# A change to a kernel

A Trainium2 kernel in raw Bass. Each change is traced through the code before it is run; then its result is given, and at the end why.

## The inputs

From the reference program:

~~~python
D_MODEL = 1024
BATCH = 1
SEQ = 512
DEPTH = 2
CHUNK = 64
N_MIXERS = 2
N_RWKV = (DEPTH + 1) // 2
N_MLSTM = DEPTH // 2
EPS = 1e-6
NEG = -1e30
RW_HEAD = 64
RW_HEADS = D_MODEL // RW_HEAD
LORA_W = 64
LORA_A = 64
LORA_G = 160
RW_SEGS = (D_MODEL, LORA_W, D_MODEL, D_MODEL, LORA_A, LORA_G)
RW_IN = sum(RW_SEGS)
GN_EPS = 64e-5
ML_HEADS = 8
ML_QK = D_MODEL // 2 // ML_HEADS
ML_V = D_MODEL // ML_HEADS
ML_QKW = 2 * ML_HEADS * ML_QK
ML_VW = ML_HEADS * ML_V
ML_IN = ML_QKW + 2 * ML_VW + 2 * ML_HEADS
CONV_W = 4
GATE_CAP = 15.0
D_FF = -(-(8 * D_MODEL) // (3 * 256)) * 256
N_RET_LAYERS = (DEPTH + 1) // 2
N_MLA_LAYERS = DEPTH // 2
ROPE_BASE = 10000.0
NORM_EPS = 1e-6
RET_HEADS = 4
RET_QK_DIM = D_MODEL // RET_HEADS
RET_V_DIM = 2 * RET_QK_DIM
RET_WIDTH = RET_HEADS * RET_V_DIM
RET_CHUNK = 128
MLA_HEADS = 16
MLA_NOPE = 128
MLA_ROPE = 64
MLA_V = 128
Q_LORA = 3 * D_MODEL // 4
KV_LORA = D_MODEL // 4
MLA_WIDTH = MLA_HEADS * MLA_V
Q_BLOCK = 128
PLE_DIM = 256
def setup_inputs(seed=0):
    out = dict(first_inputs(seed))
    for name, value in second_inputs(seed + 1).items():
        if name != "x":
            out[name + "_2"] = value
    return out
def setup_inputs(seed=0):
    import zlib
    import numpy as np
    out = dict(_drawn_inputs(seed))
    spreads = {}
    factors = {'rw_w2': 8.0,
     'rw_a0': 7.294,
     'rw_k_k': 6.302,
     'rw_k_a': 4.843,
     'rw_gn_w': 5.672,
     'rw_gn_b': 7.45,
     'ml_conv_b': 8.0,
     'ml_b_i': 23.401,
     'ml_hn_w': 4.421,
     'post_norm_g_2': 2.753,
     'ret_gn_g_2': 3.352,
     'mla_q_norm_g_2': 5.86,
     'mla_kv_norm_g_2': 3.603}
    for name, (base, spread) in spreads.items():
        noise = np.random.default_rng([zlib.crc32(name.encode()), seed]).standard_normal(out[name].shape)
        drawn = base * np.exp(spread * noise) if base else spread * noise
        out[name] = __import__('jax').numpy.asarray(drawn.astype(out[name].dtype))
    for name, factor in factors.items():
        out[name] = (out[name] * factor).astype(out[name].dtype)
    return out
~~~

## The kernel

This version passes the check below. Parts that the changes do not touch are left out, as marked.

~~~python
from contextlib import ExitStack
import numpy as np
import concourse.bass as bass
from concourse import mybir
F32 = mybir.dt.float32
F32R = mybir.dt.float32r
I32 = mybir.dt.int32
ALU = mybir.AluOpType
ACT = mybir.ActivationFunctionType
AX_X = mybir.AxisListType.X
P = 128
T = 512
D = 1024
KD = D // P
# ... lines 15 to 18 left out
SLOT = 2048
# ... lines 20 to 25 left out
MLA_HEADS, NOPE, ROPE, Q_LORA, KV_LORA, PLE = 16, 128, 64, 768, 256, 256
# ... lines 27 to 41 left out
        self.sem, self.n = sem, 0
# ... lines 43 to 60 left out
class Chip:
# ... lines 62 to 76 left out
        self.ones = self.keep("ones", [P, P])
        self.ident = self.keep("ident", [P, P])
# ... lines 79 to 86 left out
        self.bank = [ctx.enter_context(nc.psum_tensor(f"bank{n}", [P, 512], F32)) for n in range(8)]
        self.w_full = [self.sem(f"w_full{s}") for s in range(SLOTS)]
        self.pair_free = [self.sem(f"pair_free{s}") for s in range(2)]
        self.gemm_done = self.sem("gemm_done")
# ... lines 91 to 103 left out
    def tally(self, name):
        if name not in self.tallies:
            self.tallies[name] = Tally(self.sem(name))
        return self.tallies[name]
# ... lines 108 to 144 left out
    def keep_warm(self, pe, n, bank=7):
# ... lines 146 to 151 left out
    def wait_pair(self, pe, u, i=0):
        pe.wait_ge(self.pair_free[u % 2], 2 * (u // 2) + 4 * i)
    def pair(self, u):
        return self.bank[2 * (u % 2)], self.bank[2 * (u % 2) + 1]
    def wait_tile(self, eng, b, j, i=0):
        eng.wait_ge(self.gemm_done, 2 * b + j + 1 + 8 * i)
    def pe_features(self, pe, b0, u0, n, kt, rhs, before=None, split=None):
        cols = 2 * P
        def split_body(i, s):
            split.wait(pe, b0 + s, i)
            self.wait_pair(pe, u0 + s, i)
            parts = split.parts(b0 + s, kt, cols)
            for j in range(2):
                for k in range(kt):
                    if before and s == 0 and j == 0:
                        before(k)
                    mm = three(pe, self.pair(u0 + s)[j][:, :], parts, k, slice(j * P, (j + 1) * P), rhs(k),
                               k == 0, k == kt - 1)
                mm.then_inc(self.gemm_done, 1)
        if split:
            return by_four(pe, n, split_body)
        def body(i, s):
            self.wait_block(pe, b0 + s, i)
            self.wait_pair(pe, u0 + s, i)
            w = self.ring[:, (b0 + s) % SLOTS, 0:kt * cols].rearrange("p (k n) -> p k n", k=kt)
            for j in range(2):
                for k in range(kt):
                    if before and s == 0 and j == 0:
                        before(k)
                    mm = pe.matmul(self.pair(u0 + s)[j][:, :], w[:, k, j * P:(j + 1) * P], rhs(k),
                                   start=(k == 0), stop=(k == kt - 1))
                mm.then_inc(self.gemm_done, 1)
        by_four(pe, n, body)
    def pe_first(self, pe, b, u, kt, rhs, rounded, rest, split):
# ... lines 186 to 188 left out
        tiles = [(self.pair(u)[j][:, :], slice(j * P, (j + 1) * P)) for j in range(2)]
# ... lines 190 to 200 left out
    def pe_tokens(self, pe, b0, u0, n, kt, lhs, before=None, split=None, between=None):
        cols = 2 * P
        def split_body(i, s):
# ... lines 204 to 206 left out
            for j in range(2):
                for half in range(2):
                    tok = slice((2 * j + half) * P, (2 * j + half + 1) * P)
# ... lines 210 to 221 left out
        def body(i, s):
# ... lines 223 to 225 left out
            for j in range(2):
                for half in range(2):
                    for k in range(kt):
                        if before and s == 0 and j == 0 and half == 0:
                            before(k)
                        tok = (2 * j + half) * P
# ... lines 232 to 236 left out
    def pe_long(self, pe, b0, u0, tiles, halves, kt, rhs, before=None, split=None):
# ... lines 238 to 267 left out
def three(pe, out, parts, k, cols, moving, start, stop):
    (w_high, w_low), (x_high, x_low) = parts, moving
    pe.matmul(out, w_high[:, k, cols], x_high, start=start, stop=False)
    pe.matmul(out, w_high[:, k, cols], x_low, start=False, stop=False)
    return pe.matmul(out, w_low[:, k, cols], x_high, start=False, stop=stop)
class Split:
    def __init__(self, chip, b0, n, offset=None):
# ... lines 275 to 278 left out
    def high(self, act, b, i=0, cols=SLOT, behind=None):
        self.c.wait_block(act, b, i)
        if behind is not None:
            act.wait_ge(self.c.gemm_done, 2 * (behind + 1))
        elif b - self.b0 >= 2 or self.prefetched or not isinstance(i, int):
            act.wait_ge(self.c.gemm_done, 2 * (b - 1) + 8 * i)
        act.activation(self.high_buf[:, b % 2, 0:cols], self.c.ring[:, b % SLOTS, 0:cols], ACT.Copy)\
           .then_inc(self.rounded.sem, 1)
# ... lines 287 to 289 left out
    def low(self, pool, b, i=0, cols=SLOT):
        pool.wait_ge(self.rounded.sem, self.rounded.of(self.place(b)) + 4 * i)
        pool.tensor_tensor(self.c.ring_low[:, b % SLOTS, 0:cols], self.c.ring[:, b % SLOTS, 0:cols],
                           self.high_buf[:, b % 2, 0:cols].bitcast(F32), ALU.subtract).then_inc(self.rest.sem, 1)
    def wait(self, pe, b, i=0):
        pe.wait_ge(self.rest.sem, self.rest.of(self.place(b)) + 4 * i)
    def parts(self, b, kt, cols):
        return [a[:, 0:kt * cols].rearrange("p (k n) -> p k n", k=kt)
# ... lines 298 to 305 stand in the diff
        self.gain, self.shift, self.bank = gain, shift, chip.bank[bank]
        self.rstd = rstd if rstd is not None else chip.keep("rstd", [P, T])
        self.steps = {}
        own = 0 if rooted else 1
        for name, k in (("squared", own * tiles), ("mean_square", own), ("root", own), ("rstd_ready", own),
                        ("scaled", tiles if shift or high else 0), ("rounded", tiles if high else 0), ("normed", tiles)):
# ... lines 312 to 320 left out
    def square(self, act, ready=None):
        for k in range(self.tiles):
            if ready:
                ready(k)
            act.activation(self.sq(k), self.src(k), ACT.Square).then_inc(self.squared[0], 1)
    def root_and_round(self, act, each=None):
        if not self.rooted:
            act.wait_ge(self.mean_square[0], self.mean_square[1] + 1)
            act.activation(self.rstd[:, :], self.bank[:, :], ACT.Sqrt, bias=self.c.eps[:, :],
                           scale=1.0 / (self.tiles * P)).then_inc(self.root[0], 1)
# ... lines 331 to 342 left out
    def tensor(self, pe):
        for k in range(self.tiles):
            pe.wait_ge(self.squared[0], self.squared[1] + k + 1)
# ... lines 346 to 351 stand in the diff
            dve.reciprocal(self.rstd[:, :], self.rstd[:, :]).then_inc(self.rstd_ready[0], 1)
            dve.wait_ge(self.rstd_ready[0], self.rstd_ready[1] + 1)
        sem = self.scaled[0] if self.shift or self.high else self.normed[0]
        def rest(k):
            dve.wait_ge(self.rounded[0], self.rounded[1] + k + 1)
            high = self.high(k).bitcast(F32)
            if self.shift:
                dve.scalar_tensor_tensor(out=self.low(k), in0=self.dst(k), scalar=self.shift(k), in1=high,
                                         op0=ALU.add, op1=ALU.subtract).then_inc(self.normed[0], 1)
            else:
                dve.tensor_tensor(self.low(k), self.dst(k), high, ALU.subtract).then_inc(self.normed[0], 1)
# ... lines 363 to 372 left out
    def wait(self, eng, k):
        eng.wait_ge(self.normed[0], self.normed[1] + k + 1)
    def wait_high(self, eng, k):
        eng.wait_ge(self.rounded[0], self.rounded[1] + k + 1)
class Step:
    def __init__(self, chip, name, results, tally=None):
        tally = tally or chip.step_tally()
        self.name, self.sem, self.base = name, tally.sem, tally.take(results)
    def of(self, k):
        return self.base + k + 1
class Load:
    def __init__(self, chip):
        tally = chip.load_tally()
        self.sem = tally.sem
# ... lines 387 to 389 left out
        self.split, self.b0, self.norm = split, b0, norm
        split.prefetched = True
        chip.entries[chip.phase] = self
class Tail:
    def __init__(self, chip, offset, u):
        self.c, self.u, self.phase = chip, u, chip.phase
        self.sq = chip.over("tail_squares", [P, 2, T], F32, offset)
        self.acc = chip.over("tail_sum", [P, T], F32, offset + 8 * T)
        self.cols = chip.over("tail_cols", [P, T // P], F32, offset + 12 * T)
        self.root_table = chip.over("root_table", [P, 1], F32, offset + 12 * T + 32)
        self.rstd = chip.bank[5]
        self.squared, self.added = Step(chip, "tail_squared", KD), Step(chip, "tail_added", KD - 2)
        self.mean, self.root, self.inverse, self.spread = (Step(chip, "tail_" + n, 1)
                                                           for n in ("mean", "root", "inverse", "spread"))
        chip.tail = self
# ... lines 405 to 420 left out
    def add(self, dve, n):
        dve.wait_ge(self.squared.sem, self.squared.of(n))
        if n >= 2:
            dve.wait_ge(self.added.sem, self.added.of(n - 2))
        dve.tensor_tensor(self.acc[:, :], self.acc[:, :], self.sq[:, n % 2, :], ALU.add).then_inc(self.added.sem, 1)
    def tensor(self, pe):
        c, tok = self.c, lambda j: slice(j * P, (j + 1) * P)
        pe.wait_ge(self.added.sem, self.added.of(KD - 3))
        for j in range(T // P):
            pe.matmul(c.bank[4][:, j:j + 1], self.acc[:, tok(j)], c.ones[:, 0:1], start=(j == 0), stop=False)
        c.keep_warm(pe, 1)
        pe.wait_ge(self.squared.sem, self.squared.of(KD - 1))
        for j in range(T // P):
            mm = pe.matmul(c.bank[4][:, j:j + 1], self.sq[:, (KD - 1) % 2, tok(j)], c.ones[:, 0:1],
                           start=False, stop=(j == T // P - 1))
        mm.then_inc(self.mean.sem, 1)
        c.keep_warm(pe, 2)
        pe.wait_ge(self.inverse.sem, self.inverse.of(0))
        for j in range(T // P):
            mm = pe.matmul(c.bank[5][:, tok(j)], self.cols[:, j:j + 1].to_broadcast([P, P]), c.ident[:, :],
                           start=True, stop=True)
        mm.then_inc(self.spread.sem, 1)
        c.keep_warm(pe, 8)
# ... lines 444 to 469 left out
        self.split, self.b0, self.gain, self.high, self.low = split, b0, gain, high, low
        self.rounded, self.rest = (Step(chip, name, KD, chip.tally(f"{name}{chip.phase % 2}"))
                                   for name in ("entry_rounded", "entry_rest"))
        split.prefetched = True
        chip.entries[chip.phase] = self
    def parts(self, k):
        return self.high(k), self.low(k)
    def wait(self, pe, k):
        pe.wait_ge(self.rest.sem, self.rest.of(k))
# ... lines 479 to 485 left out
        self.sq = chip.over("tail_squares", [P, n, 2, T], F32, offset + 4 * n * T)
        self.squared, self.added = Step(chip, "tail_squared", n * KD), Step(chip, "tail_added", n * (KD - 2))
        self.mean = Step(chip, "tail_mean", n)
        chip.tail = self
# ... lines 490 to 492 left out
        nxt, S = self.next(), len(self.scales)
# ... lines 494 to 501 left out
        nxt, S = self.next(), len(self.scales)
# ... lines 503 to 514 left out
        S = len(self.scales)
# ... lines 516 to 521 left out
    def tensor(self, pe):
        pass
# ... lines 524 to 548 left out
MIX_ROW = {"r": 0, "w": 1, "k": 2, "v": 3, "a": 4, "g": 5}
# ... lines 550 to 560 left out
        chip.floor = chip.top
# ... lines 562 to 570 left out
def sum_heads(chip, pe, out, n, products, cols=slice(0, T)):
# ... lines 572 to 577 left out
        mm = pe.matmul(out[h * HEAD:(h + 1) * HEAD, :], chip.ident[g, col + h:col + h + 1].to_broadcast([32, HEAD]),
                       rows[g, :], start=True, stop=True)
# ... lines 580 to 598 left out
    for here, old in ((two[:, :, 0:4:3, :], f.kb), (two[:, :, 1:3, :], f.k)):
# ... lines 600 to 621 left out
def rwkv_project(chip):
    chip.limit = SBUF
# ... lines 624 to 658 left out
    b_r, b_k = chip.take_blocks(2), chip.take_blocks(4)
    b_wa, b_g, b_l, b_v = (chip.take_blocks(n) for n in (1, 1, 1, 4))
    u_r, u_k, u_wa, u_g, u_l, u_v = (chip.take_groups(n) for n in (4, 4, 1, 1, KD, 4))
    split = Split(chip, b_r, 6, offset=f.cum_offset)
# ... lines 663 to 667 left out
    squared, total_of, mean, root, inverse, spread_root = (Step(chip, "rw_norm", n) for n in (KD, KD - 1, 1, 1, 1, 1))
    unit, shift_mm, shift = Step(chip, "rw_unit", KD), Step(chip, "rw_shift_mm", 4), Step(chip, "rw_shift", 4)
    summed, scale, normed = Step(chip, "rw_summed", 8), Step(chip, "rw_scale", 4), Step(chip, "rw_normed", KD)
    part, mixed = Step(chip, "rw_part", 6 * KD), Step(chip, "rw_mixed", 6 * KD)
    x_rounded, x_rest = Step(chip, "rw_mix_rounded", 3 * KD), Step(chip, "rw_mix_rest", 3 * KD)
    first_done, low = Step(chip, "rw_first_done", 4), Step(chip, "rw_low", 2)
# ... lines 674 to 678 left out
    first, zeroed = Step(chip, "rw_first", 1), Step(chip, "rw_zeroed", 1)
# ... lines 680 to 686 left out
    def tensor(pe):
# ... lines 688 to 706 left out
        def tok(j):
            return slice(j * P, (j + 1) * P)
# ... lines 709 to 723 left out
        parts = [[a[:, n, :].rearrange("p (k n) -> p k n", k=KD) for a in (w_first_high, w_first_low)]
                 for n in range(2)]
        def first(k, n):
# ... lines 727 to 801 left out
    def scalar(act):
# ... lines 803 to 826 left out
        def mix(s, k):
            act.wait_ge(normed.sem, normed.of(k))
            row = MIX_ROW[s] * KD + k
# ... lines 830 to 921 left out
    def vector(dve):
# ... lines 923 to 942 left out
        def mix(s, k):
            row = MIX_ROW[s] * KD + k
# ... lines 945 to 1050 left out
            sp.dma_start(w_first[:, n, :], chip.io["first"][n]).then_inc(w_in[n].sem, 16)
        for i in range(4):
            chip.load(sp, b_sh + i)
            sp.dma_start(scales[i // 2][:, i % 2, :], chip.io["first"][2 + i]).then_inc(scale_in[i].sem, 16)
# ... lines 1055 to 1068 left out
    def __init__(self, chip, name, per, pairs=KD, named=False):
        self.per = per
        self.step = Step(chip, "ch_" + name, per * pairs, chip.tally("ch_" + name) if named else None)
        self.sem = self.step.sem
    def wait(self, eng, p, k=None):
        eng.wait_ge(self.sem, self.step.of(p * self.per + (self.per - 1 if k is None else k)))
def rwkv_chunks(chip):
# ... lines 1076 to 1080 left out
    chip.top = chip.x_offset
# ... lines 1082 to 1084 left out
    chip.top = low_top
# ... lines 1086 to 1097 left out
    chip.top = f.e_offset + 4 * NC_ * (2 * CHUNK + 1)
# ... lines 1099 to 1103 left out
    f.sq = chip.over("sq", [P, KD, T], F32, chip.x_offset)
# ... lines 1105 to 1108 left out
    chip.entries[chip.phase] = f
# ... lines 1110 to 1126 left out
    US = 2 * (NC_ - 1)
    gs_mm, os_mm = per("state_mm", 1, US - 2), per("state_out_mm", 1, US)
    base, grew, state = per("state_base", 1, US - 2), per("state_grew", 1, US - 2), per("state", 1, US)
    os_out, summed, late = per("state_out", 1, US - 4), per("state_summed", 1, US - 2), per("state_late", 1, 4)
    f.sq_done = per("state_square", 1, NC_ - 1)
    b_g = chip.take_blocks(1)
# ... lines 1133 to 1173 left out
    def tensor(pe):
# ... lines 1175 to 1286 left out
        def turned(n):
# ... lines 1288 to 1897 left out
    chip.limit = SBUF - 8 * SLOT
    f = chip.rwkv
    rows = chip.keep("gn_rows", [P, T])
# ... lines 1901 to 1938 left out
        parts = [[a[:, :].rearrange("p (k n) -> p k n", k=KD)
                  for a in (chip.w_high[:, (b_o + s) % 2, :], chip.ring_low[:, (b_o + s) % SLOTS, :])] for s in range(2)]
# ... lines 1941 to 1966 left out
        for n, cols in enumerate(halves):
# ... lines 1968 to 1988 left out
        for n, cols in enumerate(halves):
# ... lines 1990 to 2028 left out
    chip.floor = chip.base_floor
    return tensor, scalar, vector, gpsimd, sync
def residual(chip, dve, b0, u0, gain, tail, second_half=None):
# ... lines 2032 to 2051 left out
        self.summed, self.joined = Step(chip, "seven_summed", 4 * n), Step(chip, "seven_joined", 2 * n)
# ... lines 2053 to 2109 left out
    def low(self, dve, d, i):
        dve.wait_ge(self.summed.sem, self.summed.of(4 * d + (2 if i in (self.A11, self.S1) else 3)))
        dve.wait_ge(self.rounded.sem, self.rounded.of(7 * d + i))
        dve.tensor_tensor(self.place(d, i, 1), self.place(d, i, 0), self.high_place(d, i).bitcast(F32), ALU.subtract)\
           .then_inc(self.rest.sem, 1)
    def high(self, act, d, i):
        if i in (self.A11, self.A12):
            self.c.wait_block(act, self.blocks[d])
        elif i == self.A22:
            self.c.wait_block(act, self.blocks[d] + 1)
        else:
            n = {self.S1: 0, self.S2: 1, self.S3: 2, self.S4: 3}[i]
            act.wait_ge(self.summed.sem, self.summed.of(4 * d + n))
        if i < self.S3 and self.behind[d] is not None:
            act.wait_ge(self.c.gemm_done, 2 * (self.behind[d] + i // 2) + 2)
        elif d:
            self.wait_done(act, d - 1, i)
        act.activation(self.high_place(d, i), self.place(d, i, 0), ACT.Copy).then_inc(self.rounded.sem, 1)
# ... lines 2128 to 2148 left out
        w_high, w_low, bank = self.high_place(d, i), self.place(d, i, 1), self.bank(d, name)
# ... lines 2150 to 2161 left out
    def tensor(self, pe, d, free_a, free_d, ready):
        free_a()
        ready(self.A11)
        self.product(pe, d, self.A11, "a", True)
        free_d()
        ready(self.S1)
        self.product(pe, d, self.S1, "d", True)
        pe.wait_ge(self.seeded.sem, self.seeded.of(3 * d))
        ready(self.S2)
        self.product(pe, d, self.S2, "b", False)
        ready(self.A12)
        self.product(pe, d, self.A12, "a", False)
        pe.wait_ge(self.seeded.sem, self.seeded.of(3 * d + 2))
        ready(self.S3)
        self.product(pe, d, self.S3, "c", False)
        ready(self.S4)
        self.product(pe, d, self.S4, "b", False)
        pe.wait_ge(self.joined.sem, self.joined.of(2 * d))
        ready(self.A22)
        self.product(pe, d, self.A22, "c", False)
# ... lines 2182 to 2225 left out
    def high(self, act, n):
        act.wait_ge(self.made.sem, self.made.of(n))
        if n == 3:
            self.freed(act)
        act.activation(self.x(n, "high"), self.x(n, "raw"), ACT.Copy).then_inc(self.rounded.sem, 1)
    def low(self, dve, n):
        dve.wait_ge(self.rounded.sem, self.rounded.of(n))
        if n < 2:
            dve.wait_ge(self.made.sem, self.made.of(2 * n + 1))
        if n == 3:
            self.freed(dve)
        dve.tensor_tensor(self.x(n, "low"), self.x(n, "raw"), self.x(n, "high").bitcast(F32), ALU.subtract)\
           .then_inc(self.rest.sem, 1)
# ... lines 2239 to 2267 left out
    first = Split(chip, b0, 2)
# ... lines 2269 to 2289 left out
    rows = [(chip.io["gains"][layer, 1, n // 4][:, n % 4, :], m + 40 + n) for n in range(KD)]
# ... lines 2291 to 2293 left out
    here = [chip.tally(f"ada_here{s}") for s in range(2)]
# ... lines 2295 to 2316 left out
        def parts(k):
            return h_high[:, k, :], h_low[:, k, :]
# ... lines 2319 to 2358 left out
        def high(d, half):
            act.wait_ge(product.sem, product.of(2 + 2 * d + half))
            act.activation(hidden_place(hid_high, d, half), product_of(half), ACT.Copy).then_inc(rounded.sem, 1)
# ... lines 2362 to 2460 left out
        def low(d, half):
            dve.wait_ge(rounded.sem, rounded.of(2 + 2 * d + half))
            dve.tensor_tensor(hidden_place(hid_low, d, half), product_of(half),
                              hidden_place(hid_high, d, half).bitcast(F32), ALU.subtract).then_inc(rest.sem, 1)
# ... lines 2465 to 2604 left out
def mlstm(chip):
    m = 48
    H = ML_HEADS
    ST = T // P
# ... lines 2609 to 2627 left out
    cols = chip.keep("token_cols", [P, 7, ST, 1])
    rows = chip.keep("gate_rows", [40, 5, T])
# ... lines 2630 to 2635 left out
    rows = range(ADA_EARLY, 40)
    here = [chip.tally(f"ada_here{s}") for s in range(2)]
# ... lines 2638 to 2644 left out
    b_g, u_g = chip.take_blocks(1), chip.take_groups(1)
# ... lines 2646 to 2648 left out
    split = Split(chip, b_qk, 17)
# ... lines 2650 to 2658 left out
    sq, den, power, factor = Step(chip, "ml_sq", ST * H), Step(chip, "ml_den", 5 * H), Step(chip, "ml_pow", 2 * H), \
        Step(chip, "ml_factor", H)
    scaled, t_mm = Step(chip, "ml_scaled", ST * H), Step(chip, "ml_t_mm", H)
    half, og_ready = Step(chip, "ml_half", 2), Step(chip, "ml_og", H)
    z_mul, z_rounded, z_ready = Step(chip, "ml_z_product", H), Step(chip, "ml_z_rounded", H), Step(chip, "ml_z", H)
# ... lines 2664 to 2676 left out
    def tensor(pe):
        def parts(k):
            return h_high[:, k, :], h_low[:, k, :]
# ... lines 2680 to 2725 left out
        def turn(hd):
# ... lines 2727 to 2776 left out
        for hd in range(H):
# ... lines 2778 to 2873 left out
        for hd in range(H):
# ... lines 2875 to 2944 left out
        for hd in range(H):
# ... lines 2946 to 2987 left out
        for hd in range(H):
# ... lines 2989 to 3038 left out
        for hd in range(H):
# ... lines 3040 to 3072 left out
    def __init__(self, chip, column, tables_first=False):
        self.chip, self.column = chip, column
# ... lines 3075 to 3116 left out
    def wait(self, eng):
        eng.wait_ge(self.ready.sem, self.ready.of(0))
class Post:
    def __init__(self, chip, y, split, b0, u0):
        self.y, self.split, self.b0, self.u0 = y, split, b0, u0
        chip.post, self.chip, self.phase = self, chip, chip.phase
    def next(self):
        return self.chip.entries[self.phase + 1]
def retention(chip):
    ST, RH = T // P, RET_HEADS
    VT = RET_V // P
    WIDE = [T - i * P for i in range(ST)]
# ... lines 3129 to 3146 left out
    turn = chip.keep("turned", [P, 4, T])
    sq = chip.over("o_squared", [P, VT, T], F32, turn_offset)
# ... lines 3149 to 3151 left out
    before = chip.tail
    b_g, u_g = chip.take_blocks(8), chip.take_groups(8)
    heads = [(chip.take_blocks(4), chip.take_groups(4)) for _ in range(RH)]
    b_o, u_o = chip.take_blocks(8), chip.take_groups(4)
    split = Split(chip, b_g, b_o + 8 - b_g)
    entry = RawEntry(chip, split, b_g, lambda n: chip.fold[:, n:n + 1], lambda n: h_high[:, n, :],
                     lambda n: h_low[:, n, :])
    both, roots, inverse = Step(chip, "ret_both", 1), Step(chip, "ret_in_root", 2), Step(chip, "ret_inverse", 2)
# ... lines 3160 to 3163 left out
    turned = Step(chip, "ret_turned", 4 * 8)
# ... lines 3165 to 3170 left out
    summed = Step(chip, "ret_summed", (VT - 1) * RH)
    root, recip = Step(chip, "ret_root", RH), Step(chip, "ret_rstd", RH)
    spread, rstd_ready = Step(chip, "ret_spread", RH), Step(chip, "ret_rstd_row", RH)
    scaled, z_ready = Step(chip, "ret_scaled", RH * VT), Step(chip, "ret_z", RH * VT)
    z_rounded, z_rest = Step(chip, "ret_z_rounded", RH * VT), Step(chip, "ret_z_rest", RH * VT)
    post = Post(chip, y, split, b_o, u_o)
    def tok(j):
        return slice(j * P, (j + 1) * P)
    def later(i):
        return slice(AT[i], AT[i] + WIDE[i])
    def tensor(pe):
        h_parts = entry.parts
# ... lines 3183 to 3215 left out
        def mean_square(hd):
# ... lines 3217 to 3236 left out
        for hd, (b, u) in enumerate(heads):
# ... lines 3238 to 3328 left out
        for hd, (b, u) in enumerate(heads):
# ... lines 3330 to 3446 left out
        def finish(hd, each=None):
# ... lines 3448 to 3463 left out
        for hd in range(RH):
# ... lines 3465 to 3487 left out
        self.split, self.b_p, self.u_p, self.b_g = split, b_p, u_p, b_g
        self.x_high, self.x_low, self.pp = x_high, x_low, pp
        self.p_in = chip.over("ple_in", [P, 2, T], F32, base)
        self.sq = chip.over("y_squares", [P, 2, T], F32, base + 8 * T)
# ... lines 3492 to 3503 left out
    def tensor(self, pe):
        chip = self.c
        pe.wait_ge(self.loaded.sem, self.loaded.landed)
        chip.wait_block(pe, self.b_p)
        w = chip.ring[:, self.b_p % SLOTS, :].rearrange("p (k n) -> p k n", k=2)
        for n in range(KD):
            u = self.u_p + n // 2
            if n % 2 == 0:
                chip.wait_pair(pe, u)
            for k in range(2):
                mm = pe.matmul(chip.pair(u)[n % 2][:, :], w[:, k, n * P:(n + 1) * P], self.p_in[:, k, :],
                               start=(k == 0), stop=(k == 1))
            mm.then_inc(self.proj.sem, 1)
            if n == 0:
                pe.wait_ge(self.added.sem, self.added.of(KD - 3))
                pe.matmul(chip.bank[4][:, :], chip.ones[:, :], self.acc[:, :], start=True, stop=False)
                pe.wait_ge(self.squared.sem, self.squared.of(KD - 1))
                pe.matmul(chip.bank[4][:, :], chip.ones[:, :], self.sq[:, (KD - 1) % 2, :], start=False, stop=True)\
                  .then_inc(self.mean.sem, 1)
        pe.wait_ge(self.proj.sem, self.proj.of(KD - 1))
        pe.sem_inc(chip.gemm_done, 2)
# ... lines 3525 to 3575 left out
        def add(k):
            dve.wait_ge(self.scaled.sem, self.scaled.of(k))
            dve.tensor_tensor(x[:, k, :], x[:, k, :], y[:, k, :], ALU.add).then_inc(self.x_ready.sem, 1)
        def low(k):
            dve.wait_ge(self.rounded.sem, self.rounded.of(k))
            dve.tensor_tensor(self.x_low[:, k, :], x[:, k, :], self.x_high[:, k, :].bitcast(F32), ALU.subtract)\
               .then_inc(self.rest.sem, 1)
# ... lines 3583 to 3592 left out
    def wait(self, pe, k):
        pe.wait_ge(self.rest.sem, self.rest.of(k))
    def wait_high(self, pe, k):
        pe.wait_ge(self.rounded.sem, self.rounded.of(k))
def ple(chip, layer):
# ... lines 3598 to 3608 left out
    prod, added = Step(chip, "ple_product", KD), Step(chip, "ple_added", KD)
# ... lines 3610 to 3613 left out
    def tensor(pe):
        def parts(k):
            return x_high[:, k, :], x_low[:, k, :]
        chip.pe_first(pe, b_g, u_g, KD, parts, lambda k: entry.wait_high(pe, k), lambda k: entry.wait(pe, k), split)
        chip.pe_features(pe, b_g + 1, u_g + 1, 3, KD, parts, split=split)
# ... lines 3619 to 3650 left out
def mla(chip):
    ST, H = T // P, MLA_HEADS
    SCALE = float(NOPE + ROPE) ** -0.5
    QT, CT = Q_LORA // P, KV_LORA // P
    h_offset = chip.top
    WIDE = [T - i * P for i in range(ST)]
# ... lines 3657 to 3660 left out
    c, c_high = chip.keep("latents", [P, QT + CT, T]), chip.keep("latents_high", [P, QT + CT, T], F32R)
    c_low = chip.over("latents_low", [P, QT + CT, T], F32R, c_offset)
# ... lines 3663 to 3665 left out
    kr_raw = chip.over("k_rope", [P, T], F32, chip.top)
    kr_low = chip.keep("k_rope_low", [P, T], F32R)
    first_turn = chip.over("turned_first", [P, 4, T], F32, chip.top)
# ... lines 3669 to 3671 left out
    scaled_trig = chip.over("scaled_trig", [P, 2, T], F32, v_offset)
# ... lines 3673 to 3681 left out
    turn = chip.over("turned", [P, 4, T], F32, work)
    turn_high = chip.over("turned_high", [P, 4, T], F32R, work)
    pr = chip.over("probs", [P, sum(WIDE)], F32, work)
    pt = chip.over("probs_t", [P, sum(WIDE)], F32, work + 4 * sum(WIDE))
    k_offset = work + 8 * sum(WIDE)
    kn_high, kn_low = (chip.over("k_nope_" + n, [P, 4, T], F32R, k_offset + 16 * T * i)
                       for i, n in enumerate(("high", "low")))
    assert k_offset + 32 * T <= chip.limit
# ... lines 3690 to 3699 stand in the diff
    quarters = [(chip.take_blocks(4), chip.take_groups(7)) for _ in range(4)]
    b_o, u_o = chip.take_blocks(8), chip.take_groups(4)
    split = Split(chip, b_c, b_o + 8 - b_c)
    entry = RawEntry(chip, split, b_c, lambda n: chip.v("pre_g")[:, KD + n:KD + n + 1], lambda n: h_high[:, n, :],
                     lambda n: h_low[:, n, :])
# ... lines 3705 to 3712 stand in the diff
    up_mm = Step(chip, "mla_up_mm", 4 * 7)
    s_mm = Step(chip, "mla_scores", H * ST)
    masked, top = (Step(chip, "mla_" + n, H * ST) for n in ("masked", "max"))
    ex, inv, soft = (Step(chip, "mla_" + n, H * ST) for n in ("exp", "inverse", "softmax"))
    t_mm, t_copy = Step(chip, "mla_t_mm", H * ST), Step(chip, "mla_t_copy", H * ST)
    o_mm = Step(chip, "mla_o_mm", H)
    silu, z_ready = Step(chip, "mla_silu", H), Step(chip, "mla_z", H)
    z_rounded, z_rest = Step(chip, "mla_z_rounded", H), Step(chip, "mla_z_rest", H)
    post = Post(chip, y, split, b_o, u_o)
    def latent_parts(n):
        return c_high[:, n, :], c_low[:, n, :]
    def tok(j):
# ... lines 3725 to 3730 stand in the diff
    def tensor(pe):
        h_parts = entry.parts
# ... lines 3733 to 3742 stand in the diff
        for qt in range(4):
            b, u = quarters[qt]
            if qt and u % 2:
                pe.wait_ge(z_ready.sem, z_ready.of(4 * qt - 1))
            chip.pe_features(pe, b, u, 1, QT, latent_parts, split=split)
            if qt and u % 2 == 0:
                pe.wait_ge(z_ready.sem, z_ready.of(4 * qt - 1))
# ... lines 3750 to 3752 left out
            def up_tile(n):
# ... lines 3754 to 3766 left out
                else:
                    mm.then_inc(chip.gemm_done, 2)
            def scores(hd):
                a = hd % 4
                for j in range(ST):
# ... lines 3772 to 3774 left out
                    pe.matmul(out, qn_high[:, a, tok(j)], kn_high[:, a, keys], start=True, stop=False)
                    pe.matmul(out, qn_high[:, a, tok(j)], kn_low[:, a, keys], start=False, stop=False)
                    pe.matmul(out, qn_low[:, a, tok(j)], kn_high[:, a, keys], start=False, stop=False)
                    pe.matmul(out, qr[:, a, tok(j)], kr_high[:, keys], start=False, stop=False)
# ... lines 3779 to 3791 stand in the diff
                for i in range(ST):
                    pe.wait_ge(t_copy.sem, t_copy.of(hd * ST + i))
                    mm = pe.matmul(chip.bank[2 + hd % 2][:, i * P:T], v[:, i, (hd % 4) * P:(hd % 4 + 1) * P],
                                   pt[:, later(i)], start=(i == 0), stop=(i == ST - 1))
                mm.then_inc(o_mm.sem, 1)
            for n in range(6):
                up_tile(n)
            pe.wait_ge(raised.sem, raised.of(12 * qt + 7))
            pe.wait_ge(q_rope_high.sem, q_rope_high.of(8 * qt + 7))
            pe.wait_ge(q_rope_low.sem, q_rope_low.of(8 * qt + 7))
            pe.wait_ge(k_rope.sem, k_rope.of(0))
            pe.wait_ge(raised_rest.sem, raised_rest.of(8 * qt + 7))
# ... lines 3804 to 3806 left out
            for a in range(4):
                if a < 3:
                    scores(4 * qt + a + 1)
                if a == 0:
                    pe.wait_ge(raised.sem, raised.of(12 * qt + 11))
                values(4 * qt + a)
        pe.wait_ge(z_ready.sem, z_ready.of(H - 1))
        for r in range(4):
            for tile in range(2):
# ... lines 3816 to 3824 left out
                mm.then_inc(chip.gemm_done, 2)
        post.next().tensor(pe)
    def scalar(act):
        rope.load(act)
        act.wait_ge(before.mean.sem, before.mean.of(0))
        act.activation(rho[:, :], chip.bank[4][:, :], ACT.Sqrt, bias=chip.eps[:, :], scale=1.0 / D)\
           .then_inc(in_root.sem, 1)
# ... lines 3832 to 3843 stand in the diff
                split.high(act, b_g + n // 2 + 2, cols=SLOT if n < H - 4 else QT * 2 * P)
            act.wait_ge(gated.sem, gated.of(n))
# ... lines 3846 to 3848 left out
        q_norm.root_and_round(act, each=lambda k: gate(8 + k))
# ... lines 3850 to 3852 left out
        def round_z(n):
            act.wait_ge(z_ready.sem, z_ready.of(n))
            act.activation(z_high[:, n, :], z[:, n, :], ACT.Copy).then_inc(z_rounded.sem, 1)
        for qt in range(4):
            b, u = quarters[qt]
            split.high(act, b + 2, cols=QT * 2 * P)
            for m in range(2):
                act.wait_ge(q_raw.sem, q_raw.of(2 * qt + m))
                act.activation(turn_high[:, 2 * m + 1, :], turn[:, 2 * m, :], ACT.Copy).then_inc(q_rounded.sem, 1)
# ... lines 3862 to 3888 left out
            for a in range(4):
                hd = 4 * qt + a
                for j in range(ST):
                    n = hd * ST + j
                    act.wait_ge(top.sem, top.of(n))
                    if hd:
                        act.wait_ge(t_mm.sem, t_mm.of(hd * ST - 1))
# ... lines 3896 to 3900 left out
                if a == 0:
                    raise_tile(6)
                    raise_tile(7)
                    split.high(act, b + 5, cols=QT * 2 * P if qt < 3 else SLOT)
                if qt == 3 and a >= 2:
                    round_z(2 * a - 4)
                    round_z(2 * a - 3)
                for i in range(ST):
                    n = hd * ST + i
# ... lines 3910 to 3916 stand in the diff
        post.next().scalar(act)
    def vector(dve):
# ... lines 3919 to 3921 left out
        for n in range(QT + CT):
            u = u_c + n // 2
            chip.wait_tile(dve, b_c + n // 2, n % 2)
# ... lines 3925 to 3931 left out
            if n == 4:
                for j, f in enumerate((rope.cos, rope.sin)):
                    dve.tensor_tensor(scaled_trig[:, j, :], f[:, :], rho[:, :], ALU.mult).then_inc(trig.sem, 1)
                dve.wait_ge(trig.sem, trig.of(1))
                for f in (rope.cos, rope.sin):
                    dve.tensor_scalar(f[:, :], f[:, :], SCALE, None, ALU.mult).then_inc(trig.sem, 1)
# ... lines 3938 to 3953 stand in the diff
            dve.tensor_tensor(z[:, n, :], chip.pair(u)[n % 2][:, :], rho[:, :], ALU.mult).then_inc(gated.sem, 1)
            dve.wait_ge(gated.sem, gated.of(n))
            dve.sem_inc(chip.pair_free[u % 2], 1)
        def rest_of_z(first, last):
            for n in range(first, last):
                dve.wait_ge(z_rounded.sem, z_rounded.of(n))
                dve.tensor_tensor(z_low[:, n, :], z[:, n, :], z_high[:, n, :].bitcast(F32), ALU.subtract)\
# ... lines 3961 to 3966 stand in the diff
        gate(15)
        for qt in range(4):
            b, u = quarters[qt]
            chip.wait_tile(dve, b, 1)
            if qt == 0:
                dve.wait_ge(k_rounded.sem, k_rounded.of(0))
                dve.tensor_tensor(kr_low[:, :], kr_raw[:, :], kr_high[:, :].bitcast(F32), ALU.subtract)\
                   .then_inc(k_rope.sem, 1)
                kv_norm.wait(dve, CT - 1)
# ... lines 3976 to 3982 stand in the diff
                   .then_inc(q_raw.sem, 1)
            def rest(n):
                g = u + 1 + n // 2
                dve.wait_ge(raised.sem, raised.of(12 * qt + n))
# ... lines 3987 to 3990 left out
                else:
                    dve.tensor_tensor(kn_low[:, n - 4, :], chip.pair(g)[n % 2][:, :],
                                      kn_high[:, n - 4, :].bitcast(F32), ALU.subtract).then_inc(raised_rest.sem, 1)
                dve.wait_ge(raised_rest.sem, raised_rest.of(8 * qt + n))
                dve.sem_inc(chip.pair_free[g % 2], 1)
            def rope_low(half, g):
                rows = slice(32 * g, 32 * g + 32)
                dve.wait_ge(q_rounded.sem, q_rounded.of(2 * qt + half))
# ... lines 3999 to 4024 left out
            def normalise(hd):
                for j in range(ST):
# ... lines 4027 to 4033 left out
                    dve.tensor_scalar(pr[:, row(j)], pr[:, row(j)], s1, None, ALU.mult).then_inc(soft.sem, 1)
            def gate_head(hd):
                dve.wait_ge(o_mm.sem, o_mm.of(hd))
                dve.tensor_tensor(z[:, hd, :], z[:, hd, :], chip.bank[2 + hd % 2][:, :], ALU.mult)\
                   .then_inc(z_ready.sem, 1)
            for a in range(4):
                maxima(4 * qt + a)
                normalise(4 * qt + a)
                if a:
                    gate_head(4 * qt + a - 1)
            dve.wait_ge(split.rest.sem, split.rest.of(split.place(b + 4)))
            split.low(dve, b + 5, cols=QT * 2 * P if qt < 3 else SLOT)
            gate_head(4 * qt + 3)
        rest_of_z(0, H)
# ... lines 4048 to 4054 stand in the diff
            b = quarters[qt][0]
            if qt:
                pool.wait_ge(split.rest.sem, split.rest.of(split.place(b + 1)))
            split.low(pool, b + 2, cols=QT * 2 * P)
            split.low(pool, b + 3)
            split.low(pool, b + 4, cols=QT * 2 * P if qt < 3 else SLOT)
# ... lines 4061 to 4065 left out
def block_trunk(nc, io, phases):
    with ExitStack() as ctx:
# ... lines 4068 to 4071 left out
        for phase in phases:
            chip.begin_phase()
            first = chip.blocks
# ... lines 4075 to 4135 left out
def tiles(a):
    return np.ascontiguousarray(np.asarray(a).reshape(-1, P).T)
def weight_blocks(w, kt, cols):
    n = w.shape[1] // cols
    b = w.reshape(kt, P, n, cols).transpose(2, 1, 0, 3).reshape(n, P, kt * cols)
    return slotted(b)
# ... lines 4142 to 4165 left out
def stream_ffn(i, layer):
# ... lines 4167 to 4171 left out
    row = 0
# ... lines 4173 to 4184 left out
def stream_retention(i):
# ... lines 4186 to 4190 left out
    return [g, *heads, weight_blocks(out, 2 * KD, P)]
def stream_ple(i, layer):
    proj = i["ple_w_proj_2"][layer].reshape(2, P, D).transpose(1, 0, 2).reshape(1, P, SLOT)
    return [proj, weight_blocks(i["ple_w_gate_2"][layer], KD, 2 * P)]
def stream_mla(i):
# ... lines 4196 to 4203 stand in the diff
    for n in range(0, MLA_HEADS, 4):
        halves = [uq[:, n:n + 4, NOPE + 32 * a:NOPE + 32 * a + 32].reshape(Q_LORA, P) for a in range(2)]
        out.append(weight_blocks(np.concatenate(halves, 1), 6, 2 * P))
        out.append(weight_blocks(uq[:, n:n + 4, :NOPE].reshape(Q_LORA, 4 * P), 6, 2 * P))
# ... lines 4208 to 4291 left out
~~~

## The check

Each version is built for the chip and then run in the instruction-level simulator with its race detector on. The run must end, and the outputs must be finite and agree with the reference within bounds. A version can fail by a data race, a semaphore race, a deadlock, NaN or inf, wrong values, a read of memory that it has not written, or a refusal by the build. The simulator fills memory that was never written with NaN and refuses most reads of bytes that still belong to an earlier tile.

## Change 1, to the kernel above

~~~diff
--- before.py
+++ after.py
@@ -298,8 +298,10 @@
                 for a in (self.high_buf[:, b % 2, :], self.c.ring_low[:, b % SLOTS, :])]
 class Norm:
     def __init__(self, chip, src, dst, tiles, gain, shift=None, bank=4, rstd=None, squares=None,
-                 high=None, low=None, rooted=False):
+                 high=None, low=None, rooted=False, summed=False):
         self.rooted = rooted
+        if summed:
+            self.added = Step(chip, "norm_added", tiles - 1, chip.tally("norm_added"))
         self.high, self.low = high, low
         self.sq = squares or dst
         self.c, self.src, self.dst, self.tiles = chip, src, dst, tiles
@@ -346,6 +348,15 @@
             mm = pe.matmul(self.bank[:, :], self.c.ones[:, :], self.sq(k),
                            start=(k == 0), stop=(k == self.tiles - 1))
         mm.then_inc(self.mean_square[0], 1)
+    def add(self, dve, k):
+        dve.wait_ge(self.squared[0], self.squared[1] + k + 1)
+        if k > 1:
+            dve.wait_ge(self.added.sem, self.added.of(k - 2))
+        dve.tensor_tensor(self.sq(0), self.sq(0), self.sq(k), ALU.add).then_inc(self.added.sem, 1)
+    def tensor_summed(self, pe):
+        pe.wait_ge(self.added.sem, self.added.of(self.tiles - 2))
+        pe.matmul(self.bank[:, :], self.c.ones[:, :], self.sq(0), start=True, stop=True)\
+          .then_inc(self.mean_square[0], 1)
     def vector(self, dve, each=None):
         if not self.rooted:
             dve.wait_ge(self.root[0], self.root[1] + 1)
@@ -3690,10 +3701,10 @@
     before = chip.tail
     q_norm = Norm(chip, lambda n: c[:, n, :], lambda n: c[:, n, :], QT,
                   lambda n: chip.v("q_g")[:, n:n + 1], squares=lambda n: c_sq[:, n, :], rstd=rstd,
-                  high=lambda n: c_high[:, n, :], low=lambda n: c_low[:, n, :])
+                  high=lambda n: c_high[:, n, :], low=lambda n: c_low[:, n, :], summed=True)
     kv_norm = Norm(chip, lambda n: c[:, QT + n, :], lambda n: c[:, QT + n, :], CT,
                    lambda n: chip.v("kv_g")[:, n:n + 1], squares=lambda n: c_sq[:, QT + n, :], rstd=rope.ang,
-                   bank=5, high=lambda n: c_high[:, QT + n, :], low=lambda n: c_low[:, QT + n, :])
+                   bank=5, high=lambda n: c_high[:, QT + n, :], low=lambda n: c_low[:, QT + n, :], summed=True)
     b_c, u_c = chip.take_blocks(4), chip.take_groups(4)
     b_r, u_r = chip.take_blocks(1), chip.take_groups(1)
     b_g, u_g = chip.take_blocks(8), chip.take_groups(8)
@@ -3705,8 +3716,8 @@
     in_root, inverse, trig = Step(chip, "mla_in_root", 1), Step(chip, "mla_in_inverse", 1), Step(chip, "mla_trig", 4)
     gated = Step(chip, "mla_gated", H)
     lat = Step(chip, "mla_latent", QT + CT)
-    k_raw, k_rounded, k_rope = Step(chip, "mla_k_raw", 4), Step(chip, "mla_k_rounded", 1), Step(chip, "mla_k_rope", 1)
-    turned = Step(chip, "mla_turned", 4 * 5)
+    k_raw, k_rounded, k_rope = Step(chip, "mla_k_raw", 1), Step(chip, "mla_k_rounded", 1), Step(chip, "mla_k_rope", 1)
+    turned = Step(chip, "mla_turned", 5 + 4 * 4)
     q_raw, q_rounded = Step(chip, "mla_q_raw", 2 * 4), Step(chip, "mla_q_rounded", 2 * 4)
     q_rope_high, q_rope_low = Step(chip, "mla_q_rope_high", 8 * 4), Step(chip, "mla_q_rope_low", 8 * 4)
     raised, raised_rest = Step(chip, "mla_raised", 4 * 12), Step(chip, "mla_raised_rest", 4 * 8)
@@ -3725,6 +3736,9 @@
         return slice(j * P, (j + 1) * P)
     def later(i):
         return slice(AT[i], AT[i] + WIDE[i])
+    def turned_place(i):
+        bank, first = ((0, 0), (1, P), (5, 2 * P), (1, 0))[i]
+        return chip.bank[bank][:, first:first + WIDE[i]]
     def row(j, first=0, last=None):
         at_ = P * (j * (j + 1) // 2)
         return slice(at_ + first * P, at_ + (j + 1 if last is None else last) * P)
@@ -3733,10 +3747,15 @@
         chip.pe_first(pe, b_c, u_c, KD, h_parts, lambda n: entry.wait_high(pe, n), lambda n: entry.wait(pe, n), split)
         before.sums(pe, 4)
         chip.pe_features(pe, b_c + 1, u_c + 1, 3, KD, h_parts, split=split)
-        chip.pe_features(pe, b_r, u_r, 1, KD, h_parts, split=split)
+        split.wait(pe, b_r)
+        chip.wait_pair(pe, u_r)
+        parts = split.parts(b_r, KD, P)
+        for k in range(KD):
+            mm = three(pe, chip.pair(u_r)[0][:, :], parts, k, slice(0, P), h_parts(k), k == 0, k == KD - 1)
+        mm.then_inc(chip.gemm_done, 2)
         chip.pe_features(pe, b_g, u_g, 4, KD, h_parts, split=split)
-        q_norm.tensor(pe)
-        kv_norm.tensor(pe)
+        q_norm.tensor_summed(pe)
+        kv_norm.tensor_summed(pe)
         chip.pe_features(pe, b_g + 4, u_g + 4, 4, KD, h_parts, split=split)
         q_norm.wait(pe, QT - 1)
         kv_norm.wait(pe, CT - 1)
@@ -3779,13 +3798,11 @@
                     pe.matmul(out, qr[:, a, tok(j)], kr_low[:, keys], start=False, stop=True).then_inc(s_mm.sem, 1)
             def values(hd):
                 for i in range(ST):
-                    n = hd * ST + i
-                    if n >= 2:
-                        pe.wait_ge(t_copy.sem, t_copy.of(n - 2))
+                    out = turned_place(i)
                     for j in range(i, ST):
                         if i == 0:
                             pe.wait_ge(soft.sem, soft.of(hd * ST + j))
-                        mm = pe.transpose(chip.bank[i % 2][:, tok(j)], pr[:, row(j, i, i + 1)], chip.ident[:, :])
+                        mm = pe.transpose(out[:, tok(j - i)], pr[:, row(j, i, i + 1)], chip.ident[:, :])
                     mm.then_inc(t_mm.sem, 1)
                 if hd >= 2:
                     pe.wait_ge(z_ready.sem, z_ready.of(hd - 2))
@@ -3832,12 +3849,12 @@
         split.high(act, b_c + 2)
         split.high(act, b_c + 3)
         rope.scalar(act)
-        for n in range(2, 4):
-            split.high(act, b_c + n + 2)
+        split.high(act, b_r, cols=KD * P)
+        split.high(act, b_g)
         q_norm.square(act, ready=lambda n: act.wait_ge(lat.sem, lat.of(n)))
         kv_norm.square(act, ready=lambda n: act.wait_ge(lat.sem, lat.of(QT + n)))
         split.high(act, b_g + 1)
-        act.wait_ge(k_raw.sem, k_raw.of(3))
+        act.wait_ge(k_raw.sem, k_raw.of(0))
         act.activation(kr_high[:, :], kr_raw[:, :], ACT.Copy).then_inc(k_rounded.sem, 1)
         def gate(n):
             if n % 2:
@@ -3910,7 +3927,7 @@
                     act.wait_ge(t_mm.sem, t_mm.of(n))
                     if hd:
                         act.wait_ge(o_mm.sem, o_mm.of(hd - 1))
-                    act.activation(pt[:, later(i)], chip.bank[i % 2][:, i * P:T], ACT.Copy)\
+                    act.activation(pt[:, later(i)], turned_place(i), ACT.Copy)\
                        .then_inc(t_copy.sem, 1)
         for n in range(4, H):
             round_z(n)
@@ -3938,16 +3955,18 @@
         def turn_pair(n, out, x1, x2, cos=rope.cos[:, :], sin=rope.sin[:, :]):
             for m, (a, b) in enumerate(((x1, cos), (x2, sin), (x2, cos), (x1, sin))):
                 dve.tensor_tensor(out[:, m, :], a[:, :], b, ALU.mult).then_inc(turned.sem, 1)
-            dve.wait_ge(turned.sem, turned.of(4 * n + 3))
+            dve.wait_ge(turned.sem, turned.of(5 + 4 * n + 3))
         chip.wait_tile(dve, b_r, 1)
         dve.wait_ge(trig.sem, trig.of(3))
-        turn_pair(0, first_turn, *chip.pair(u_r), scaled_trig[:, 0, :], scaled_trig[:, 1, :])
+        x = chip.pair(u_r)[0]
+        dve.tensor_tensor(first_turn[:, 0, :], x[:, :], scaled_trig[:, 0, :], ALU.mult).then_inc(turned.sem, 1)
+        for g in range(4):
+            here, there = (slice(32 * a, 32 * a + 32) for a in (g, g ^ 1))
+            dve.scalar_tensor_tensor(out=first_turn[there, 1, :], in0=x[here, :], scalar=-1.0 if g % 2 else 1.0,
+                                     in1=scaled_trig[here, 1, :], op0=ALU.mult, op1=ALU.mult).then_inc(turned.sem, 1)
+        dve.wait_ge(turned.sem, turned.of(4))
         dve.sem_inc(chip.pair_free[u_r % 2], 2)
-        for g in range(4):
-            rows = slice(32 * g, 32 * g + 32)
-            a = 2 * (g % 2)
-            dve.tensor_tensor(kr_raw[rows, :], first_turn[rows, a, :], first_turn[rows, a + 1, :],
-                              ALU.add if g % 2 else ALU.subtract).then_inc(k_raw.sem, 1)
+        dve.tensor_tensor(kr_raw[:, :], first_turn[:, 0, :], first_turn[:, 1, :], ALU.add).then_inc(k_raw.sem, 1)
         def gate(n):
             u = u_g + n // 2
             chip.wait_tile(dve, b_g + n // 2, n % 2)
@@ -3961,6 +3980,10 @@
                    .then_inc(z_rest.sem, 1)
         for n in range(8):
             gate(n)
+            if 1 <= n < QT:
+                q_norm.add(dve, n)
+            elif n == QT:
+                kv_norm.add(dve, 1)
         q_norm.vector(dve, each=lambda k: gate(8 + k))
         kv_norm.vector(dve)
         gate(14)
@@ -3976,7 +3999,7 @@
                 dve.wait_ge(gated.sem, gated.of(H - 1))
             else:
                 dve.wait_ge(o_mm.sem, o_mm.of(4 * qt - 1))
-            turn_pair(qt + 1, turn, *chip.pair(u))
+            turn_pair(qt, turn, *chip.pair(u))
             dve.sem_inc(chip.pair_free[u % 2], 2)
             for half, op in enumerate((ALU.subtract, ALU.add)):
                 dve.tensor_tensor(turn[:, 2 * half, :], turn[:, 2 * half, :], turn[:, 2 * half + 1, :], op)\
@@ -4048,7 +4071,7 @@
         post.next().vector(dve)
     def gpsimd(pool):
         for b in range(b_c + 2, quarters[0][0]):
-            split.low(pool, b)
+            split.low(pool, b, cols=KD * P if b == b_r else SLOT)
         for n in range(2):
             split.low(pool, quarters[0][0] + n, cols=QT * 2 * P)
         for qt in range(4):
@@ -4196,8 +4219,8 @@
     w = i["mla_w_in_2"][0]
     c = Q_LORA + KV_LORA
     r1, r2 = w[:, c:c + 32], w[:, c + 32:c + 64]
-    rope_w = np.concatenate([r1] * 4 + [r2] * 4, 1)
-    out = [weight_blocks(w[:, :c], KD, 2 * P), weight_blocks(rope_w, KD, 2 * P),
+    rope_w = np.concatenate([r1, r2] * 2, 1)
+    out = [weight_blocks(w[:, :c], KD, 2 * P), weight_blocks(rope_w, KD, P),
            weight_blocks(w[:, c + ROPE:], KD, 2 * P)]
     uq = i["mla_w_uq_2"][0].reshape(Q_LORA, MLA_HEADS, NOPE + ROPE)
     uk, uv = i["mla_w_uk_2"][0], i["mla_w_uv_2"][0]
~~~

### Trace

1. The hunks in order:
   - `Norm` gains `summed`, a `Step` on tally "norm_added", `add` (DVE sums squares into `sq(0)`) and `tensor_summed` (one matmul).
   - Both MLA norms pass `summed=True`.
   - `k_raw` goes from 4 results to 1, and `turned` from 20 to 21.
   - `turned_place` puts transposes at bank 0 columns 0:512, bank 1 128:512, bank 5 256:512 and bank 1 0:128.
   - The key-rope product becomes one 128-column tile in `pair(u_r)[0]`.
   - `values` drops its `t_copy.of(n - 2)` wait.
   - ACT rounds 1024 columns of `b_r` and waits on one `k_raw`. The `pt` copies read `turned_place(i)`.
   - The DVE key rotation now crosses quadrants. Adds are interleaved with gates, and `turn_pair` is renumbered.
   - Pool takes 1024 columns for `b_r`, and the host packs `[r1, r2] * 2`.

2. Host block and GEMM. `rope_w` is 1024 x 128, so `weight_blocks(rope_w, KD, P)` gives n = 1 and 8*128 = 1024 columns. The block count stays one. `split.parts(b_r, KD, P)` reads 0:1024. ACT writes `high_buf` over `KD * P` columns and Pool writes `ring_low` over the same columns, so every byte read is written. The old loop `range(2, 4)` gave `b_c+4 = b_r` and `b_c+5 = b_g`, and the two new calls name those same blocks. The operands agree.

3. Counts on `gemm_done`. The old block incremented once per tile, twice in all. The new one does `then_inc(chip.gemm_done, 2)` on the last matmul. `wait_tile(dve, b_r, 1)` needs 2*b_r + 2, which is reached exactly then. DVE still gives `pair_free` 2 after `turned.of(4)`. Later blocks see unchanged totals.

4. Rotation arithmetic. Partitions hold x1, x2, x1, x2 by quadrant.
   - For g = 0, here = 0:32 and there = 32:64, so x1*sin with +1 lands in the x2 quadrant. The result there is x2*cos + x1*sin.
   - For g = 1, here = 32:64 and there = 0:32, scalar -1.0, so the result is x1*cos - x2*sin.
   - g = 3 repeats g = 1 at 96:128 -> 64:96.

   This matches the old subtract on even g and add on odd g. The old code used the same trig per quadrant for both halves, so `scaled_trig[here]` carries the needed frequencies. `in0` is the only PSUM tensor, and the SBUF input starts on the same partition. All 128 rows of plane 1 are written before the final add.

5. Counts of `turned`. One multiply plus four give 5, and `of(4)` is base+5. `turn_pair(0, ...)` adds four and waits `of(8)` = base+9. `turn_pair(3, ...)` waits `of(20)` = base+21, and 21 are reserved. `k_raw.of(0)` is one increment against one. No count is short.

6. Summed norms. For q, adds k = 1..5 wait for squares 2..6. From k = 2 they wait `added.of(k-2)`, so the in-place accumulation is fenced. PE waits `added.of(4)`, the fifth add. kv takes one more result on the same tally, and its `of(0)` is the sixth. The increments come from one DVE in order, q before kv, so no early fill is possible. The sum uses six and two squares, as the six and two accumulating matmuls did. The group is whole with `start=True, stop=True`.

7. Could the adds deadlock? DVE `add(1)` after `gate(1)` needs ACT `square(1)`, which needs `lat` from earlier DVE work. ACT performs all squares before waiting for `k_raw.of(0)`, and DVE emits `k_raw` before any gate. PE reaches `tensor_summed` after gate tiles 0..7. The last add follows `gate(6)`, whose tile is already issued. No cycle forms.

8. Transposes, data level. For i = 1, j = 1..3 go to `out[:, 0:384]`, bank 1 columns 128:512. For i = 3, j = 3 goes to bank 1 columns 0:128. i = 0 fills bank 0, and i = 2 fills bank 5 columns 256:512. Within a head these bytes are disjoint. Before the next head's transposes, the PV loop waits `t_copy.of(hd*ST+i)` for i = 0..3, so the previous copies have finished. Bytes are never overwritten early. The copy width is `WIDE[i]`, equal to `later(i)`.

9. Transposes, bank level. Does anything separate PE's i = 3 write in bank 1 from ACT's i = 1 copy of bank 1? The only waits PE has in the transpose loop are `if i == 0: pe.wait_ge(soft.sem, ...)`. At hd = 0, ACT waits `t_mm.of(0)` and copies bank 0, then waits `t_mm.of(1)` and reads bank 1 128:512. PE meanwhile issues two transposes for i = 2 and then the i = 3 transpose into bank 1. For i = 3 the old wait was `t_copy.of(n-2)`, precisely i = 1's copy. It is gone. The Trainium skill's PSUM page says PE writing and ScalarE reading one bank and quadrant collide even at disjoint columns. The pair is open in time: ACT must first drain 512 columns of bank 0 before its 384-column copy, while PE has only three short transposes left.

10. Bank 5. PE issues `scores(4*qt+a+1)` before `values(4*qt+a)`. The score banks are in left-out lines, so whether bank 5 is also being read by the mask or exp work of the next head is not settled here. kv_norm's use of bank 5 ends before the quarters.

11. PSUM bits. A transpose with start clears bits of bank 1 but not data, and no accumulation group is open there, so ACT would still see right values at the byte level. The remaining doubt is whether the race detector works by bank or by byte. The check counts a bank conflict as a race, and no printed line orders the pair in step 9.

12. Weighing. The norm, rope and block changes balance in counts and arithmetic. The one opening is the bank 1 pair, possible in every head from hd = 0, with a possible second in bank 5. A data race by PSUM bank conflict is the likeliest first failure. A detector that compares only bytes would let the version through.

Verdict before the run: it fails with a data race (chance of passing: 47 in 100).

### Result

The version failed with a data race.

~~~text
PsumBankConflict: PSUM bank conflict (core 0): DVE READ(bank5) and the earlier PE WRITE(bank5) both use PSUM bank 5, partitions 0-31, and nothing orders them: the earlier instruction is PE instruction #11892 and engine DVE is only synchronized with PE instructions through #11873.
Prior Instruction I-14120 :  PE Matmult out=[dt.float32@bank5_set+384:[[512, 128], [1, 128]]] in=[dt.float32@ident_5_53_set:[[128, 128], [1, 128]], dt.float32@probs_203_251_set+1024:[[1280, 128], [1, 128]]] start_tensor_calc=True stop_tensor_calc=True is_transpose=True tile_size=(128, 128) tile_position=(0, 0)  update:S[step26]++1
Current Instruction I-23514 : DVE TensorTensor wait:S[step20]>=332 out=[dt.float32@bank5_set+128:[[512, 128], [1, 128]]] in=[dt.float32@bank5_set+128:[[512, 128], [1, 128]], dt.float32@const_9_57_set+960:[[1090, 128], [1, 128]]] op=AluOpType.add  update:S[step21]++1
~~~

## Trying a fix

The message pairs PE's transpose into bank 5, columns 384:512 (probs offset 1024: j = 3, i = 2), with a DVE add on bank 5 columns 128:256, likely the next head's diagonal mask for j = 1. This settles what step 10 left open. PE issues `scores(4 * qt + a + 1)` before `values(4 * qt + a)`, so DVE may mask those scores while PE transposes; DVE knows PE only through #11873, and the write is #11892. The `(5, 2 * P)` entry set it off. A repair has to keep transposes out of the score banks. Bank 0 is the printed place already reserved for them, once ACT has copied i = 0. Step 9's bank 1 pair is the same slip: i = 3 needs the copy of i = 1. One wait on `t_copy` from i = 2 on supplies both.

~~~diff
--- before.py
+++ after.py
@@ -3738,5 +3738,5 @@
         return slice(AT[i], AT[i] + WIDE[i])
     def turned_place(i):
-        bank, first = ((0, 0), (1, P), (5, 2 * P), (1, 0))[i]
+        bank, first = ((0, 0), (1, P), (0, 2 * P), (1, 0))[i]
         return chip.bank[bank][:, first:first + WIDE[i]]
     def row(j, first=0, last=None):
@@ -3800,4 +3800,6 @@
                 for i in range(ST):
                     out = turned_place(i)
+                    if i >= 2:
+                        pe.wait_ge(t_copy.sem, t_copy.of(hd * ST + i - 2))
                     for j in range(i, ST):
                         if i == 0:
~~~

For i = 2 and i = 3, PE now waits until ACT has copied the earlier tile of the same bank; the PV loop's four `t_copy` waits cover the next head. No wait closes a cycle, since copies 0 and 1 need only transposes already issued and the previous head's `o_mm`. Counts and space are unchanged. The remaining risk is a second fault in the summed norms or key rope, whose left-out buffers may overlap; their printed counts and arithmetic balance. Chance of passing: 86 in 100.

The patched version passed the check.

The run confirms that the patched order passes the check; it was not run on a chip. The patch cures the fault: i = 2 leaves bank 5, and i = 2 and 3 wait for the copy in their bank, giving up that overlap. No run tested the `i = 3` wait alone. That the DVE add is the next head's mask is inferred, because the lines of the masking are left out. The forecast's "has to keep transposes out of the score banks" is too strong: the rule asks only that the two engines' accesses be ordered. The forecast's "need only" is too strong: ACT's queue first holds `raise_tile(6)`.

## Why change 1 failed

The PSUM page and the message give the rule: two engines may not use one bank and quadrant together, even at disjoint columns. Before the change, transposes kept to banks 0 and 1, and `t_copy.of(n - 2)` held each until ACT had emptied its bank. On a chip this can raise `PSUM_COLLISION`, return wrong reads and drop DVE writes.

The trace in hindsight. The forecast of a data race was right. Step 9 decided it with another pair, bank 1, which is truly unordered: the removed `t_copy.of(n - 2)` protected it, and the patched version puts an equal wait back for i = 3. No run reports that pair. The reported bank 5 pair appears only as a doubt in steps 10 and 12, left open because the score banks are in left-out lines; the result settles it. Step 12's "The one opening is the bank 1 pair" therefore falls short: the second opening, which it calls possible, is real. The doubt in steps 11 and 12 about a byte-only detector is settled too: the two reported accesses share no column, and the check still objected. The recounted numbers in steps 3, 5, 6 and 9 hold.

To carry over. When a change moves a tile into the unused columns of a PSUM bank or drops a wait on its evacuation, list every engine using that bank and quadrant, including work for the next head already issued, and find what orders each pair of accesses by two different engines, whether one wait or a chain of waits.
